# A change to a kernel

A Trainium2 kernel in raw Bass. Each change is traced through the code before it is run; then its result is given, and at the end why.

## The inputs

From the reference program:

~~~python
D_MODEL = 1024
BATCH = 1
SEQ = 1024
DEPTH = 1
N_MIXERS = 2
CHUNK = 64
NORM_EPS = 1e-6
ML_HEADS = 4
ML_QK_DIM = D_MODEL // (2 * ML_HEADS)
ML_V_DIM = D_MODEL // ML_HEADS
ML_QK_WIDTH = ML_HEADS * ML_QK_DIM
ML_V_WIDTH = ML_HEADS * ML_V_DIM
ML_PROJ = 2 * ML_QK_WIDTH + 2 * ML_V_WIDTH + 2 * ML_HEADS
ML_GATE_CAP = 15.0
GDN_K_HEADS = 8
GDN_V_HEADS = 16
GDN_HEAD_DIM = 128
GDN_KEY_WIDTH = GDN_K_HEADS * GDN_HEAD_DIM
GDN_VAL_WIDTH = GDN_V_HEADS * GDN_HEAD_DIM
GDN_CONV_DIM = 2 * GDN_KEY_WIDTH + GDN_VAL_WIDTH
GDN_CONV_WIDTH = 4
GDN_PROJ = GDN_CONV_DIM + GDN_VAL_WIDTH + 2 * GDN_V_HEADS
D_FF = ((8 * D_MODEL + 3 * 256 - 1) // (3 * 256)) * 256
N_ML_LAYERS = (DEPTH + N_MIXERS - 1) // N_MIXERS
N_GDN_LAYERS = DEPTH // N_MIXERS
kernel_name = 'hybrid_mlstm_gdn_adaln_block'
_drawn_inputs = setup_inputs
def setup_inputs(seed: int = 0) -> dict:
    key = jax.random.key(seed)
    ks = jax.random.split(key, 20)
    f32 = jnp.float32
    def nrm(k, shape, scale):
        return jax.random.normal(k, shape, f32) * scale
    x = nrm(ks[0], (BATCH, SEQ, D_MODEL), 1.0)
    c = nrm(ks[1], (BATCH, D_MODEL), 1.0)
    ada_w = nrm(ks[2], (DEPTH, D_MODEL, 6 * D_MODEL), 0.5 * D_MODEL ** -0.5)
    ada_b = nrm(ks[3], (DEPTH, 6 * D_MODEL), 0.02)
    ml_w_in = nrm(ks[4], (N_ML_LAYERS, D_MODEL, ML_PROJ), D_MODEL ** -0.5)
    i_bias = nrm(ks[5], (N_ML_LAYERS, ML_HEADS), 0.1)
    f_bias = jnp.linspace(3.0, 6.0, ML_HEADS, dtype=f32)[None, :] + nrm(ks[6], (N_ML_LAYERS, ML_HEADS), 0.1)
    ml_b_if = jnp.concatenate([i_bias, f_bias], axis=-1)
    ml_norm_w = 1.0 + nrm(ks[7], (N_ML_LAYERS, ML_V_WIDTH), 0.02)
    ml_w_out = nrm(ks[8], (N_ML_LAYERS, ML_V_WIDTH, D_MODEL), ML_V_WIDTH ** -0.5)
    gdn_w_in = nrm(ks[9], (N_GDN_LAYERS, D_MODEL, GDN_PROJ), D_MODEL ** -0.5)
    gdn_conv_w = nrm(ks[10], (N_GDN_LAYERS, GDN_CONV_WIDTH, GDN_CONV_DIM), GDN_CONV_WIDTH ** -0.5)
    gdn_a_log = jnp.log(jax.random.uniform(ks[11], (N_GDN_LAYERS, GDN_V_HEADS), f32, 1.0, 16.0))
    dt = jnp.exp(jax.random.uniform(ks[12], (N_GDN_LAYERS, GDN_V_HEADS), f32,
                                    math.log(1e-3), math.log(1e-1)))
    gdn_dt_bias = dt + jnp.log(-jnp.expm1(-dt))
    gdn_norm_w = 1.0 + nrm(ks[13], (N_GDN_LAYERS, GDN_HEAD_DIM), 0.02)
    gdn_w_out = nrm(ks[14], (N_GDN_LAYERS, GDN_VAL_WIDTH, D_MODEL), GDN_VAL_WIDTH ** -0.5)
    ffn_w_gate_up = nrm(ks[15], (DEPTH, D_MODEL, 2 * D_FF), D_MODEL ** -0.5)
    ffn_w_down = nrm(ks[16], (DEPTH, D_FF, D_MODEL), D_FF ** -0.5)
    final_norm_w = 1.0 + nrm(ks[17], (D_MODEL,), 0.02)
    return {'x': x, 'c': c, 'ada_w': ada_w, 'ada_b': ada_b,
            'ml_w_in': ml_w_in, 'ml_b_if': ml_b_if, 'ml_norm_w': ml_norm_w, 'ml_w_out': ml_w_out,
            'gdn_w_in': gdn_w_in, 'gdn_conv_w': gdn_conv_w, 'gdn_a_log': gdn_a_log,
            'gdn_dt_bias': gdn_dt_bias, 'gdn_norm_w': gdn_norm_w, 'gdn_w_out': gdn_w_out,
            'ffn_w_gate_up': ffn_w_gate_up, 'ffn_w_down': ffn_w_down, 'final_norm_w': final_norm_w}
def setup_inputs(seed=0):
    import zlib
    import numpy as np
    out = dict(_drawn_inputs(seed))
    spreads = {}
    factors = {}
    for name, (base, spread) in spreads.items():
        noise = np.random.default_rng([zlib.crc32(name.encode()), seed]).standard_normal(out[name].shape)
        drawn = base * np.exp(spread * noise) if base else spread * noise
        out[name] = jnp.asarray(drawn.astype(out[name].dtype))
    for name, factor in factors.items():
        out[name] = (out[name] * factor).astype(out[name].dtype)
    return out
~~~

## The kernel

This version passes the check below. Parts that the changes do not touch are left out, as marked.

~~~python
from contextlib import ExitStack
import concourse.bass as bass
from concourse import mybir
F32 = mybir.dt.float32
F32R = mybir.dt.float32r
ALU = mybir.AluOpType
ACT = mybir.ActivationFunctionType
P = 128
D = 1024
S = 1024
NT = S // P
KD = D // P
NH = 4
DK = 128
DV = 256
# ... lines 16 to 18 left out
HALF = 512
UW = 2 * D
EPS = 1e-6
CAP = 15.0
MASKED = 1e30
U_HEAD = 3
# ... lines 25 to 32 stand in the diff
    with ExitStack() as ctx:
        base = (nc.sbuf_base + 63) // 64 * 64
        ctx.enter_context(nc.sbuf_tensor("arena", [P, (212800 - 64) // 4], F32))
# ... lines 36 to 40 left out
        wH = at("wH", [P, 3, UW], 65536, F32R)
        wL = at("wL", [P, 3, UW], 90112, F32R)
# ... lines 43 to 46 left out
        hg = at("hg", [P, NT, D], G0)
        sc2 = at("sc2", [P, D], G0)
        sh2 = at("sh2", [P, D], G0 + 4096)
        hn2 = at("hn2", [P, 2, D], G0 + 8192)
# ... lines 51 to 63 left out
        acc = at("acc", [P, HALF], X0 + 28704)
        x2 = at("x2", [P, NT, D], X0)
        gb = at("gb", [P, D], X0 + 32768)
# ... lines 67 to 69 left out
        wg_raw = at("wg_raw", [P, KD, GATE_ROWS], X0 + 35072)
# ... lines 71 to 81 left out
        ones = at("ones", [P, P], Z0 + 11808)
        maskb = at("maskb", [P, P], Z0 + 12320)
        nwb = at("nwb", [P, DV], Z0 + 12832)
        brow = at("brow", [P, HALF], Z0 + 13856)
        adarow = at("adarow", [P, HALF], Z0 + 15904)
# ... lines 87 to 99 left out
        hrs = at("hrs", [P, NH * NT], Y0 + 1216)
# ... lines 101 to 114 left out
        AD = ctx.enter_context(nc.psum_tensor("AD", [P, HALF], F32))
        QK_BANKS = [O[0], O[1], ST[0], ST[1]]
        Y_BANKS = [OP[0], OP[1], DC, AD]
        XT_BANKS = [ST[0], ST[1], O[0], O[1]]
        MOD_BANKS = [DC, AD]
        GU_BANKS = [O[0], O[1], ST[0], ST[1]]
        def sem(name):
            return ctx.enter_context(nc.semaphore(name))
        c_in, bif_in, wg_in, b1_in = sem("c_in"), sem("bif_in"), sem("wg_in"), sem("b1_in")
        ada0_in = [sem(f"ada0_in{i}") for i in range(4)]
        x_in = [sem(f"x_in{i}") for i in range(NT)]
        x2_in = [sem(f"x2_in{i}") for i in range(4)]
        raw_in = sem("raw_in")
        ada_in = [sem(f"ada_in{i}") for i in range(2)]
        brow_in, rows_out, bc_in, nw_in, mod_out = (sem("brow_in"), sem("rows_out"), sem("bc_in"), sem("nw_in"),
                                                     sem("mod_out"))
        sc2_in, sh2_in, g1_in, g2_in, fw_in = sem("sc2_in"), sem("sh2_in"), sem("g1_in"), sem("g2_in"), sem("fw_in")
        out_done = sem("out_done")
        const_0, const_ok, ones_ok, rows_set = sem("const_0"), sem("const_ok"), sem("ones_ok"), sem("rows_set")
# ... lines 134 to 139 stand in the diff
        w_H, w_L, w_scaled = sem("w_H"), sem("w_L"), sem("w_scaled")
        wg_zero, wg_H, wg_L, gates_mm = sem("wg_zero"), sem("wg_H"), sem("wg_L"), sem("gates_mm")
        b15_ok, g_act, g_dve, rT_mm, rT_cp, thr_ok = (sem("b15_ok"), sem("g_act"), sem("g_dve"), sem("rT_mm"),
                                                      sem("rT_cp"), sem("thr_ok"))
        qk_mm, qk_ev, v_mm, v_ev, v_one = sem("qk_mm"), sem("qk_ev"), sem("v_mm"), sem("v_ev"), sem("v_one")
        masked, e_ok, st_mm, kwpt, qs_ok = sem("masked"), sem("e_ok"), sem("st_mm"), sem("kwpt"), sem("qs_ok")
        op_mm, th_ok, gate_ok = sem("op_mm"), sem("th_ok"), sem("gate_ok")
        o_mm, dc_mm, c_ok = sem("o_mm"), sem("dc_mm"), sem("c_ok")
# ... lines 148 to 154 stand in the diff
        def slot(k):
            return k % 3
        def unit_weights(k, width):
            return tuple(w[:, slot(k), :].rearrange("p (k n) -> p k n", n=width) for w in (wH, wL))
        def piece(t, i):
            return t[:, i * D:(i + 1) * D]
# ... lines 161 to 166 left out
        def _(sp):
            def load_unit(u, first=False):
                if not first:
                    sp.wait_ge(w_L, u * 2)
                src = w_units[u] if isinstance(u, int) else w_units[bass.ds(u, 1), :, :].rearrange("a p n -> (a p) n")
                sp.dma_start(raw[:], src).then_inc(raw_in, 16)
            sp.dma_start(craw[:], c_col).then_inc(c_in, 16)
            def ada_first_tile(k):
                if k >= 4:
                    sp.wait_ge(acc0_ok, KD * (k - 3))
                sp.dma_start(ada0[:, k % 4], ada_first[k]).then_inc(ada0_in[k % 4], 16)
            for t in range(NT):
                sp.dma_start(xin[:, t, :], x[t]).then_inc(x_in[t], 16)
                if t == 0:
                    sp.dma_start(b1[:], ada_first_b).then_inc(b1_in, 16)
# ... lines 182 to 184 left out
            sp.dma_start(wg_raw[:], w_gates).then_inc(wg_in, 16)
# ... lines 186 to 189 left out
            def ada_item(h, i, first):
                if not (first and i < 2):
                    sp.wait_ge(acc_ok, h * 16 + i - 1)
# ... lines 193 to 207 stand in the diff
                    sp.wait_ge(rows_out, 32)
                    m_src, s_src, n_src = scan_rows[0, 0:1, :], scan_rows[1, 0:1, :], norm_w[0:1, :]
                else:
                    sp.wait_ge(gate_ok, h * NT)
                    m_src, s_src = (scan_rows[i, bass.ds(h, 1), :] for i in range(2))
                    n_src = norm_w[bass.ds(h, 1), :]
                sp.dma_start(Mb[:], m_src.to_broadcast([P, S])).then_inc(bc_in, 16)
                sp.dma_start(sI[:], s_src.to_broadcast([P, S])).then_inc(bc_in, 16)
                sp.dma_start(nwb[:], n_src.to_broadcast([P, DV])).then_inc(nw_in, 16)
                ada_bias(h, 0, first)
                ada_item(h, 0, first)
                ada_item(h, 1, first)
                load_unit(h * 3 + 4)
                for i in range(2, 16):
# ... lines 222 to 230 stand in the diff
            sp.wait_ge(o_mm, NT * NH)
            sp.wait_ge(dc_mm, (NT - 1) * NH)
            sp.wait_ge(c_ok, (NT - 1) * NH)
            sp.wait_ge(e_ok, NT * NH)
            sp.wait_ge(kwpt, NT * NH)
            sp.wait_ge(qs_ok, (NT - 1) * NH)
            sp.wait_ge(ad_mm, 2 * NH)
# ... lines 238 to 243 stand in the diff
                sp.wait_ge(f_out, t + 1)
                sp.dma_start(out[t], x2[:, t, :]).then_inc(out_done, 16)
            sp.wait_ge(out_done, 16 * NT)
        @block.gpsimd
        def _(pool):
            nc.gpsimd.memset(ones[:], 1.0).then_inc(ones_ok, 1)
# ... lines 250 to 256 left out
                                    pattern=[[1, P]], channel_multiplier=-1).then_inc(const_ok, 1)
            pool.dma_start(bcol[0:NH, :], b_if[0:NH, :]).then_inc(bif_in, 16)
# ... lines 259 to 267 stand in the diff
                    pool.wait_ge(m_H, 2 * k + half + 1)
                    if k == 1 and half == 0:
                        pool.wait_ge(m_L, 2)
                    nc.gpsimd.tensor_tensor(hL[:, k, cols], xnT[:, k, cols], hH[:, k, cols].bitcast(F32),
                                            ALU.subtract).then_inc(m_L, 1)
            pool.wait_ge(acc0_ok, KD * KD)
            nc.gpsimd.memset(rows[0:GATE_ROWS, A_, :], 0.0).then_inc(rows_set, 1)
            nc.gpsimd.memset(row(DD), 0.0).then_inc(rows_set, 1)
# ... lines 276 to 282 stand in the diff
                    pool.dma_start(scan_rows[0], row(M_)).then_inc(rows_out, 16)
                pool.wait_ge(bc_in, h * 32 + 32)
                mv = Mb[:].rearrange("p (c l) -> p c l", l=P)
                nc.gpsimd.tensor_tensor(mv, mv, maskb[:].unsqueeze(1).to_broadcast([P, NT, P]),
                                        ALU.add).then_inc(masked, 1)
                pool.wait_ge(qk_ev, h * 4 + 4)
                for c in range(NT + 1):
                    if 1 <= c < NT:
                        if c >= 2:
                            pool.wait_ge(o_mm, h * NT + c - 1)
                        elif not first:
                            pool.wait_ge(o_mm, h * NT)
                        nc.gpsimd.tensor_tensor(qs[:, c % 2, :], qT[:, c * P:(c + 1) * P],
                                                sI[:, c * P:(c + 1) * P], ALU.mult).then_inc(qs_ok, 1)
                    if 1 <= c:
                        pool.wait_ge(hc_ok, h * NT + c)
                        pool.wait_ge(gate_ok, h * NT + c)
# ... lines 300 to 324 stand in the diff
            pool.wait_ge(y_g, 4 * NT)
            pool.dma_start(gb[:], mod_rows[6:8, :].rearrange("(o a) n -> o (a n)", o=1).to_broadcast([P, D])).then_inc(g2_in, 16)
            pool.wait_ge(g2_in, 16)
            def scale_down(u, g):
                pool.wait_ge(raw_in, u * 16 + 16)
                rv = raw[:].rearrange("p (f n) -> p f n", n=D)
                nc.gpsimd.tensor_tensor(rv, rv, gb[:].unsqueeze(1).to_broadcast([P, 2, D]),
                                        ALU.mult).then_inc(w_scaled, 1)
            scale_down(U_FF + 3, 0)
            with pool.Fori(1, NG - 1) as g:
# ... lines 335 to 337 left out
        def _(act):
            def split_H(u, k, free=None, pieces=(0, 1), down=None):
                for i in pieces:
# ... lines 341 to 346 left out
                    nc.scalar.copy(piece(wH[:, slot(k), :], i), piece(raw, i)).then_inc(w_H, 1)
# ... lines 348 to 354 left out
            def evac_xT(t, j):
                act.wait_ge(n_tr, 2 * t + j + 1)
                nc.scalar.copy(xnT[:, 4 * j:4 * j + 4, t * P:(t + 1) * P],
                               XT_BANKS[2 * (t % 2) + j][:].rearrange("p (k n) -> p k n", n=P)).then_inc(xT_ok[j], 1)
            for t in range(NT):
# ... lines 360 to 363 left out
                if t:
                    root(t - 1)
# ... lines 366 to 378 stand in the diff
                    act.wait_ge(xT_ok[0], NT)
                elif k == 4:
                    act.wait_ge(xT_ok[1], NT)
# ... lines 382 to 385 left out
                for half in range(2):
                    cols = slice(half * HALF, (half + 1) * HALF)
                    act.wait_ge(m_x, 2 * k + half + 1)
                    nc.scalar.copy(hH[:, k, cols], xnT[:, k, cols]).then_inc(m_H, 1)
# ... lines 390 to 397 left out
            def gates_scalar():
                act.wait_ge(b15_ok, 1)
                for j in range(2):
                    act.wait_ge(gates_mm, j + 1)
                    nc.scalar.activation(rows[0:GATE_ROWS, T_, j * HALF:(j + 1) * HALF], OP[j][0:GATE_ROWS, :],
                                         ACT.Tanh, bias=bcol15[0:GATE_ROWS, :], scale=1.0 / CAP).then_inc(g_act, 1)
# ... lines 404 to 410 left out
            def og_high(t):
                for j in range(2):
                    act.wait_ge(og_tr, 2 * t + j + 1)
                    nc.scalar.copy(hH[:, 4 * j:4 * j + 4, t * P:(t + 1) * P],
                                   og_banks(t)[j][:].rearrange("p (k n) -> p k n", n=P)).then_inc(og_H, 1)
            def head(h, first, last=False):
# ... lines 417 to 427 left out
                for t in range(NT):
                    act.wait_ge(v_mm, h * NT + t + 1)
                    nc.scalar.copy(va[:, t, 0:DV], OP[t % 2][:, 0:DV]).then_inc(v_ev, 1)
# ... lines 431 to 545 left out
        def _(dve):
# ... lines 547 to 553 left out
            def sum1(k, r0, r1):
                for r in range(r0, r1):
                    if r == 0:
                        dve.wait_ge(ada0_in[k % 4], 16 * (k // 4 + 1))
                        if k >= 2:
                            dve.wait_ge(mod1_mm, k - 1)
                        nc.vector.tensor_scalar(acc0[:, k % 2, :], ada0[:, k % 4, 0, :], cact[:, 0:1], None,
                                                ALU.mult).then_inc(acc0_ok, 1)
                    else:
                        dve.wait_ge(acc0_ok, k * KD + r)
                        nc.vector.scalar_tensor_tensor(acc0[:, k % 2, :], ada0[:, k % 4, r, :], cact[:, r:r + 1],
                                                       acc0[:, k % 2, :], ALU.mult, ALU.add).then_inc(acc0_ok, 1)
            def mod_column(k):
                dve.wait_ge(mod1_mm, k + 1)
                if k == 0:
                    dve.wait_ge(b1_ok, 1)
                cols = slice(2 * k, 2 * k + 2)
                nc.vector.tensor_tensor(mod1[:, cols], MOD_BANKS[k % 2][:, cols], b1[:, cols],
                                        ALU.add).then_inc(mod1_ok, 1)
# ... lines 573 to 580 left out
            def low(t):
                for j in range(2):
                    dve.wait_ge(n_H, 2 * t + j + 1)
                    cols = slice(t * P, (t + 1) * P)
                    nc.vector.tensor_tensor(hL[:, 4 * j:4 * j + 4, cols], ST[j][:].rearrange("p (k n) -> p k n", n=P),
                                            hH[:, 4 * j:4 * j + 4, cols].bitcast(F32), ALU.subtract).then_inc(n_L, 1)
            def norm1(t):
                inverse(t)
                if t not in POOL_X:
                    nc.vector.tensor_scalar(xin[:, t, :], xin[:, t, :], rstd[:, t:t + 1], None,
                                            ALU.mult).then_inc(n_hn, 1)
            def evac_xT(t):
                dve.wait_ge(n_tr, 2 * t + 2)
                nc.vector.tensor_copy(xnT[:, 4:8, t * P:(t + 1) * P],
                                      XT_BANKS[2 * (t % 2) + 1][:].rearrange("p (k n) -> p k n",
                                                                             n=P)).then_inc(xT_ok[1], 1)
            def low1(k, half):
                cols = slice(half * HALF, (half + 1) * HALF)
                dve.wait_ge(m_H, 2 * k + half + 1)
                nc.vector.tensor_tensor(hL[:, k, cols], xnT[:, k, cols], hH[:, k, cols].bitcast(F32),
                                        ALU.subtract).then_inc(m_L, 1)
            for t in range(NT + 1):
# ... lines 603 to 606 left out
                if t >= 3:
                    evac_xT(t - 3)
                if t == NT - 1:
                    dve.wait_ge(b1_in, 16)
                    b1_scale = b1[:].rearrange("p (k m) -> p k m", m=2)[:, :, 0:1]
# ... lines 612 to 626 stand in the diff
            sum1(1, 2, KD)
            mod_column(1)
            split_L(0, 0, pieces=(1,))
            sum1(2, 0, KD)
            mod_column(2)
            sum1(3, 0, KD)
            sum1(4, 0, KD)
            for k in range(3, KD):
                mod_column(k)
                if k + 2 < KD:
                    sum1(k + 2, 0, KD)
            dve.wait_ge(bif_in, 32)
            nc.vector.tensor_scalar(bcol15[:], bcol[:], 1.0 / CAP, None, ALU.mult).then_inc(b15_ok, 1)
            split_L(1, 1)
            def gates_rows():
                dve.wait_ge(g_act, 4)
                dve.wait_ge(rows_set, 4)
                nc.vector.tensor_tensor_scan(row(NB), row(MR), row(NL), 0.0, ALU.mult, ALU.add).then_inc(g_dve, 1)
                dve.wait_ge(g_dve, 1)
                nc.vector.scalar_tensor_tensor(row(A_), row(T_), CAP, row(NB), ALU.mult, ALU.add).then_inc(g_dve, 1)
                nc.vector.tensor_scalar(rows[0:NH, DD, P:S:P], rows[0:NH, NB, P - 1:S - 1:P], -1.0, None,
                                        ALU.mult).then_inc(g_dve, 1)
# ... lines 649 to 652 left out
                nc.vector.tensor_tensor(mp[0:NH, 1:NT], rows[0:NH, M_, P - 1:S - 1:P], rows[0:NH, DD, P:S:P],
                                        ALU.add).then_inc(rT_cp, 1)
                dve.wait_ge(rT_cp, 1)
                nc.vector.tensor_tensor(row(SI).rearrange("p (c l) -> p c l", l=P),
                                        mp[0:NH, :].unsqueeze(2).to_broadcast([NH, NT, P]),
                                        row(M_).rearrange("p (c l) -> p c l", l=P), ALU.subtract).then_inc(g_dve, 1)
                nc.vector.tensor_tensor(row(A_, 32, 32 + NH), row(NB), row(M_), ALU.subtract).then_inc(g_dve, 1)
            def gates_columns():
                dve.wait_ge(rT_mm, 1)
                for n, t in enumerate((aT, tT)):
                    ins = nc.vector.tensor_copy(t[:].rearrange("p (h c) -> p c h", h=NH),
# ... lines 664 to 669 stand in the diff
                                        ALU.add).then_inc(h_var, 1)
            def head_rstd(b):
                dve.wait_ge(h_sd, b + 1)
                nc.vector.reciprocal(four(hsd, 4 * b), four(hsd, 4 * b)).then_inc(h_rs, 1)
# ... lines 674 to 684 stand in the diff
                    cols = slice(t * P, (t + 1) * P)
                    nc.vector.tensor_tensor(hL[:, 4 * j:4 * j + 4, cols],
                                            og_banks(t)[j][:].rearrange("p (k n) -> p k n", n=P),
                                            hH[:, 4 * j:4 * j + 4, cols].bitcast(F32), ALU.subtract).then_inc(og_L, 1)
            def head(h, first, last=False):
                if first:
                    nc.vector.memset(va[:, :, DV:DV + 1], 1.0).then_inc(v_one, 1)
# ... lines 692 to 694 left out
                    split_L(h * 3 + 3, 0)
                    dve.wait_ge(thr_ok, 1)
# ... lines 697 to 702 stand in the diff
                    dve.wait_ge(e_ok, n + 1)
                    if c >= 2:
# ... lines 705 to 709 left out
                    nc.vector.tensor_scalar(kw[:, c % 2, :], ST[c % 2][:, P:2 * P], E[:, c % 2, P - 1:P], None, ALU.mult)
                    nc.vector.tensor_tensor(PT[:, c % 2, :], ST[c % 2][:, 0:P], E[:, c % 2, :],
                                            ALU.mult).then_inc(kwpt, 1)
                def state(c):
                    dve.wait_ge(dc_mm, h * (NT - 1) + c + 1)
                    if c == 0:
                        if not first:
                            dve.wait_ge(o_mm, h * NT)
                        nc.vector.tensor_copy(C[:], DC[:, 0:DV + 1]).then_inc(c_ok, 1)
                    else:
                        dve.wait_ge(c_ok, h * (NT - 1) + c)
                        e = (c + 1) * P - 1
                        nc.vector.scalar_tensor_tensor(C[:], C[:], sI[:, e:e + 1], DC[:, 0:DV + 1], ALU.mult,
                                                       ALU.add).then_inc(c_ok, 1)
                def divide(c):
# ... lines 725 to 731 left out
                    nc.vector.tensor_scalar(d, O[c % 2][:, DV:DV + 1], d, None, ALU.max).then_inc(den_ok, 1)
# ... lines 733 to 735 left out
                    if c >= 2:
                        dve.wait_ge(hg_ok, n - 1)
                        dve.wait_ge(hms_ok, n - 1)
                    elif not first:
                        dve.wait_ge(hg_ok, h * NT)
                        dve.wait_ge(hms_ok, h * NT)
                    nc.vector.tensor_scalar(hc[:, c % 2, :], O[c % 2][:, 0:DV], rden[:, c % 2:c % 2 + 1], None,
                                            ALU.mult).then_inc(hc_ok, 1)
                def gating(c):
# ... lines 745 to 748 left out
                    if c >= 2:
                        dve.wait_ge(hg_ok, n - 1)
                    elif not first:
                        dve.wait_ge(hg_ok, h * NT)
                    nc.vector.scalar_tensor_tensor(gate[:, c % 2, :], th[:, c % 2, :], 1.0, nwb[:], ALU.add,
                                                   ALU.mult).then_inc(gate_ok, 1)
                def ada_item(i):
                    n = h * 16 + i
                    dve.wait_ge(ada_in[i % 2], h * 128 + (i // 2) * 16 + 16)
                    k = i % KD
                    if not (first and i == 0):
                        dve.wait_ge(acc_ok, n)
                    if k == 0:
                        if not (first and i == 0):
                            dve.wait_ge(ad_mm, h * 2 + i // KD)
                        nc.vector.tensor_scalar(acc[:], ada[:, i % 2, :], cact[:, 0:1], None,
                                                ALU.mult).then_inc(acc_ok, 1)
# ... lines 766 to 776 stand in the diff
                    if c < NT:
                        weighted(c)
                    if c:
# ... lines 780 to 789 stand in the diff
                        if c == 5:
                            head_var(0)
                        if c == 6:
# ... lines 793 to 802 stand in the diff
            head(NH - 1, False, True)
            def y_tile(n):
                j, t = divmod(n, NT)
                if n == 0:
                    dve.wait_ge(g1_in, 16)
                    dve.wait_ge(hg_ok, NH * NT)
# ... lines 809 to 813 left out
                nc.vector.tensor_tensor(tmp[:, n % 2, :], Y_BANKS[n % 4][:, 0:DV], gb[:, j * DV:(j + 1) * DV],
                                        ALU.mult).then_inc(y_g, 1)
                dve.wait_ge(y_g, n + 1)
                cols = slice(j * DV, (j + 1) * DV)
# ... lines 818 to 826 stand in the diff
                    split_L(U_OUT + 2, 2)
            y_tile(NT - 1)
# ... lines 829 to 838 left out
            for t in range(NT + 2):
                if t < NT:
                    y_tile(3 * NT + t)
                if 1 <= t <= NT:
# ... lines 843 to 847 left out
                    nc.vector.scalar_tensor_tensor(hn2[:, (t - 1) % 2, :], x2[:, t - 1, :], rstd[:, i:i + 1], sc2[:],
                                                   ALU.mult, ALU.mult).then_inc(n_hn, 1)
                if t >= 2:
                    low(t - 2)
            def product(f_count, f, half):
# ... lines 853 to 857 left out
                nc.vector.tensor_tensor(stage[:, f, half * HALF:(half + 1) * HALF], sg[:, half, :],
                                        GU_BANKS[2 * half + 1][:], ALU.mult).then_inc(st_ok, 1)
            def act_low(f_count, f, half):
# ... lines 861 to 863 left out
                nc.vector.tensor_tensor(actL[:, f, cols], stage[:, f, cols], actH[:, f, cols].bitcast(F32),
                                        ALU.subtract).then_inc(a_L, 1)
# ... lines 866 to 904 left out
            def finish(t):
# ... lines 906 to 910 left out
                nc.vector.scalar_tensor_tensor(x2[:, t, :], x2[:, t, :], rstd[:, i:i + 1], fw[:], ALU.mult,
                                               ALU.mult).then_inc(f_out, 1)
# ... lines 913 to 919 left out
        def _(pe):
# ... lines 921 to 941 left out
            def mod_columns(k):
                pe.wait_ge(acc0_ok, KD * (k + 1))
                for m in range(2):
                    ins = nc.tensor.matmul(MOD_BANKS[k % 2][:, 2 * k + m:2 * k + m + 1],
                                           acc0[:, k % 2, m * P:(m + 1) * P], ones[:, 0:1], start=True, stop=True)
                ins.then_inc(mod1_mm, 1)
# ... lines 948 to 954 stand in the diff
                        for k in range(4):
                            ins = nc.tensor.transpose(XT_BANKS[2 * (t % 2) + j][:, k * P:(k + 1) * P],
# ... lines 957 to 960 left out
                pe.wait_ge(wg_L, 1)
                wg = [w[:, 2, 0:KD * P].rearrange("p (k n) -> p k n", n=P) for w in (wH, wL)]
                ws = unit_weights(0, 2 * DK)
                for k in range(KD):
# ... lines 965 to 968 left out
                    for half in range(2):
                        pe.wait_ge(m_L, 2 * k + half + 1)
                        hs = h_cols(half)(k)
                        last = k == KD - 1
                        for m in range(2):
                            ins = three(QK_BANKS[2 * half + m][:], tuple(w[:, k, m * DK:(m + 1) * DK] for w in ws),
                                        hs, k, k, last)
                            if last:
                                ins.then_inc(qk_mm, 1)
                        ins = three(OP[half][:], tuple(w[:, k, :] for w in wg), hs, k, k, last)
                        if last:
# ... lines 980 to 987 left out
            def row_transposes():
                pe.wait_ge(g_dve, 7)
                for c in range(NT):
                    ins = nc.tensor.transpose(AD[:, c * GATE_ROWS:(c + 1) * GATE_ROWS],
# ... lines 992 to 999 stand in the diff
                    elif t == 1:
                        pe.wait_ge(kwpt, NH * NT)
                    elif t == 2 and j == 1:
                        pe.wait_ge(hc_ok, NH * NT)
                    else:
                        pe.wait_ge(og_L, 2 * (t - 2) + j + 1)
                    for k in range(4):
                        ins = nc.tensor.transpose(og_banks(t)[j][:, k * P:(k + 1) * P],
                                                  hg[:, t, (4 * j + k) * P:(4 * j + k + 1) * P], ident[:])
                    ins.then_inc(og_tr, 1)
            def head(h, first, last=False):
                if first:
                    start()
                else:
                    pe.wait_ge(w_L, h * 6 + 2)
                    pe.wait_ge(hc_ok, h * NT)
# ... lines 1016 to 1021 stand in the diff
                    if t >= 2:
# ... lines 1023 to 1027 left out
                    project(OP[t % 2][:, 0:DV], h_tile(t),
# ... lines 1029 to 1035 left out
                wo = unit_weights(2, DV)
                for c in range(NT):
# ... lines 1038 to 1044 left out
                        pe.wait_ge(th_ok, n - 1)
                    else:
# ... lines 1047 to 1063 stand in the diff
                    if c == 0:
                        pe.wait_ge(v_ev, h * NT + NT)
                    if c >= 2:
                        pe.wait_ge(hc_ok, n - 1)
                    if c:
                        pe.wait_ge(qs_ok, h * (NT - 1) + c)
                        pe.wait_ge(c_ok, h * (NT - 1) + c)
                        nc.tensor.matmul(O[c % 2][:, 0:DV + 1], qs[:, c % 2, :], C[:], start=True, stop=False)
                    nc.tensor.matmul(O[c % 2][:, 0:DV + 1], PT[:, c % 2, :], va[:, c, :], start=(c == 0),
                                     stop=True).then_inc(o_mm, 1)
                    if c < NT - 1:
                        nc.tensor.matmul(DC[:, 0:DV + 1], kw[:, c % 2, :], va[:, c, :], start=True,
                                         stop=True).then_inc(dc_mm, 1)
            head(0, True)
            with pe.Fori(1, NH - 1) as h:
                head(h, False)
            head(NH - 1, False, True)
            def y_tile(n):
# ... lines 1082 to 1084 left out
                if j == 0:
                    pe.wait_ge(og_L, 2 * t + 2)
                if n >= 4:
                    pe.wait_ge(y_g, n - 3)
                else:
                    pe.wait_ge((th_ok, th_ok, c_ok, ad_ev)[n], (NH * NT, NH * NT, NH * (NT - 1), 2 * NH)[n])
# ... lines 1091 to 1096 stand in the diff
                    out_transposes(t + 2)
            for n in range(NT, 3 * NT):
# ... lines 1099 to 1103 left out
            def gate_up(f_count, k, between=(None, None)):
                ws = unit_weights(k, 2 * P)
                for half in range(2):
                    n = f_count * 2 + half
                    for m in range(2):
                        if half == 0 and between[m]:
                            between[m]()
                        if not isinstance(n, int) or n >= 2:
                            pe.wait_ge((sg_ok, st_ok)[m], n - 1)
                        if isinstance(n, int) and n < 2:
# ... lines 1114 to 1175 left out
    first = mods[[1, 0]].reshape(2, KD, P, KD, P).transpose(3, 2, 1, 0, 4).reshape(KD, P, KD, 2 * P)
# ... lines 1177 to 1197 left out
    args.append(nc.dram_tensor("mod_rows", (8, HALF), F32, kind="Internal").ap())
# ... lines 1199 to 1201 left out
~~~

## The check

Each version is built for the chip and then run in the instruction-level simulator with its race detector on. The run must end, and the outputs must be finite and agree with the reference within bounds. A version can fail by a data race, a semaphore race, a deadlock, NaN or inf, wrong values, a read of memory that it has not written, or a refusal by the build. The simulator fills memory that was never written with NaN and refuses most reads of bytes that still belong to an earlier tile.

## Change 1, to the kernel above

~~~diff
--- before.py
+++ after.py
@@ -25,8 +25,7 @@
 U_OUT = U_HEAD * NH
 U_FF = U_OUT + 4
 NU = U_FF + 3 * NG
-ADA_AT = (0, 2, 4, 6, 8, 11, 14, 16, 16)
-POOL_X = ()
+POOL_X = (2, 5)
 GATE_ROWS = 36
 def build(nc, x, c_col, ada_first, ada_first_b, ada_rest, ada_rest_b, w_units, w_gates, b_if, norm_w, final_w, out,
           scan_rows, mod_rows):
@@ -134,6 +133,7 @@
         c_act = sem("c_act")
         b1_ok, acc0_ok, mod1_mm, mod1_ok = sem("b1_ok"), sem("acc0_ok"), sem("mod1_mm"), sem("mod1_ok")
         xT_ok = [sem(f"xT_ok{j}") for j in range(2)]
+        n_hnp = sem("norm_scaled_pool")
         m_x, m_H, m_L, sc2_ok = sem("modulated"), sem("modulated_H"), sem("modulated_L"), sem("sc2_ok")
         n_ms, n_var, n_sd, n_rstd, n_hn, n_sh, n_tr, n_H, n_L = (
             sem(f"norm_{s}") for s in ("ms", "var", "sd", "rstd", "scaled", "shifted", "transposed", "H", "L"))
@@ -148,7 +148,8 @@
         den_ok, rden_ok, hc_ok, hms_ok, hg_ok = sem("den_ok"), sem("rden_ok"), sem("hc_ok"), sem("hms_ok"), sem("hg_ok")
         acc_ok, ad_mm, ad_ev = sem("acc_ok"), sem("ad_mm"), sem("ad_ev")
         h_var, h_sd, h_rs = sem("h_var"), sem("h_sd"), sem("h_rs")
-        og_n, og_tr, og_H, og_L = sem("og_n"), sem("og_tr"), sem("og_H"), sem("og_L")
+        og_n = [sem(f"og_n{i}") for i in range(2)]
+        og_tr, og_H, og_L = sem("og_tr"), sem("og_H"), sem("og_L")
         y_mm, y_g, y_ev = sem("y_mm"), sem("y_g"), sem("y_ev")
         gu_mm, sg_ok, st_ok, a_H, a_L = sem("gu_mm"), sem("sg_ok"), sem("st_ok"), sem("a_H"), sem("a_L")
         d_mm, d_ev, f_out = sem("d_mm"), sem("d_ev"), sem("f_out")
@@ -193,15 +194,15 @@
                 sp.dma_start(ada[:, i % 2, :],
                                ada_rest[bass.ds(h * 16 + i, 1), :, :].rearrange("a p n -> (a p) n")
                                if not first else ada_rest[i]).then_inc(ada_in[i % 2], 16)
+            def mod_store(n):
+                sp.wait_ge(ad_ev, n + 1)
+                sp.dma_start(mod_rows[bass.ds(n, 1), :] if not isinstance(n, int) else mod_rows[n:n + 1, :],
+                             adarow[0:1, :]).then_inc(mod_out, 16)
             def ada_bias(h, half, first):
                 if not (first and half == 0):
-                    sp.wait_ge(ad_mm, h * 2 + half)
+                    mod_store(h * 2 + half - 1)
                 sp.dma_start(brow[0:1, :], ada_rest_b[bass.ds(h * 2 + half, 1), :] if not first
                                else ada_rest_b[half:half + 1, :]).then_inc(brow_in, 16)
-            def mod_store(h, half, first):
-                sp.wait_ge(ad_ev, h * 2 + half + 1)
-                sp.dma_start(mod_rows[bass.ds(h * 2 + half, 1), :] if not first else mod_rows[half:half + 1, :],
-                               adarow[0:1, :]).then_inc(mod_out, 16)
             def head(h, first):
                 load_unit(h * 3 + 3)
                 if first:
@@ -222,9 +223,7 @@
                     ada_item(h, i, first)
                     if i == 12:
                         load_unit(h * 3 + 5)
-                        mod_store(h, 0, first)
                         ada_bias(h, 1, first)
-                mod_store(h, 1, first)
             head(0, True)
             with sp.Fori(1, NH) as h:
                 head(h, False)
@@ -238,6 +237,7 @@
             for i in range(4):
                 sp.dma_start(x2[:, 2 * i:2 * i + 2, :],
                              x[2 * i:2 * i + 2].rearrange("t p n -> p t n")).then_inc(x2_in[i], 16)
+            mod_store(2 * NH - 1)
             with sp.Fori(U_OUT + 3, NU) as u:
                 load_unit(u)
             for t in range(NT):
@@ -259,9 +259,14 @@
             pool.dma_start(bcol[32:32 + NH, :], b_if[NH:2 * NH, :]).then_inc(bif_in, 16)
             for t in POOL_X:
                 pool.wait_ge(n_rstd, t + 1)
-                pool.wait_ge(n_hn, t)
                 nc.gpsimd.tensor_scalar(xin[:, t, :], xin[:, t, :], rstd[:, t:t + 1], None,
-                                        ALU.mult).then_inc(n_hn, 1)
+                                        ALU.mult).then_inc(n_hnp, 1)
+            pool.wait_ge(wg_in, 16)
+            pool.wait_ge(wg_zero, 2)
+            wgH, wgL = (w[:, 2, 0:KD * P].rearrange("p (k n) -> p k n", n=P)[:, :, 0:GATE_ROWS] for w in (wH, wL))
+            nc.gpsimd.tensor_copy(wgH, wg_raw[:]).then_inc(wg_H, 1)
+            pool.wait_ge(wg_H, 1)
+            nc.gpsimd.tensor_tensor(wgL, wg_raw[:], wgH.bitcast(F32), ALU.subtract).then_inc(wg_L, 1)
             for k in range(1, KD):
                 for half in range(2):
                     cols = slice(half * HALF, (half + 1) * HALF)
@@ -276,7 +281,14 @@
             nc.gpsimd.memset(row(MR), 1.0).then_inc(rows_set, 1)
             pool.wait_ge(rows_set, 3)
             nc.gpsimd.memset(rows[0:NH, MR, 0:S:P], 0.0).then_inc(rows_set, 1)
-            def head(h, first):
+            def head_norm(t):
+                pool.wait_ge(h_rs, 2 * (t // 4) + 2)
+                pool.wait_ge(hg_ok, (NH - 1) * NT + t + 1)
+                hv = hg[:, t, :].rearrange("p (h v) -> p h v", h=NH)
+                rs = hrs[:].rearrange("p (h t) -> p t h", t=NT)[:, t, :]
+                nc.gpsimd.tensor_tensor(hv, hv, rs.unsqueeze(2).to_broadcast([P, NH, DV]),
+                                        ALU.mult).then_inc(og_n[1], 1)
+            def head(h, first, last=False):
                 if first:
                     pool.wait_ge(g_act, 5)
                     pool.dma_start(scan_rows[1], row(SI)).then_inc(rows_out, 16)
@@ -300,25 +312,23 @@
                         dst = (hg[:, c - 1, 0:DV] if first else hg[:, c - 1, bass.ds(h * DV, DV)])
                         nc.gpsimd.tensor_tensor(dst, hc[:, (c - 1) % 2, :], gate[:, (c - 1) % 2, :],
                                                 ALU.mult).then_inc(hg_ok, 1)
+                    if last and c == 7:
+                        head_norm(1)
             head(0, True)
-            with pool.Fori(1, NH) as h:
+            with pool.Fori(1, NH - 1) as h:
                 head(h, False)
+            head(NH - 1, False, True)
+            pool.wait_ge(mod_out, 16 * 2)
+            pool.dma_start(gb[:], mod_rows[0:2, :].rearrange("(o a) n -> o (a n)", o=1).to_broadcast([P, D])).then_inc(g1_in, 16)
+            for t in range(3, NT, 2):
+                head_norm(t)
             pool.wait_ge(mod_out, 16 * 2 * NH)
-            pool.dma_start(gb[:], mod_rows[0:2, :].rearrange("(o a) n -> o (a n)", o=1).to_broadcast([P, D])).then_inc(g1_in, 16)
-            pool.wait_ge(og_n, 2)
-            for t in range(2, NT):
-                pool.wait_ge(h_rs, 2 * (t // 4) + 2)
-                if t == 2:
-                    pool.wait_ge(hg_ok, NH * NT)
-                hv = hg[:, t, :].rearrange("p (h v) -> p h v", h=NH)
-                rs = hrs[:].rearrange("p (h t) -> p t h", t=NT)[:, t, :]
-                nc.gpsimd.tensor_tensor(hv, hv, rs.unsqueeze(2).to_broadcast([P, NH, DV]), ALU.mult).then_inc(og_n, 1)
             pool.wait_ge(og_tr, 2 * NT)
             pool.dma_start(sh2[:], mod_rows[2:4, :].rearrange("(o a) n -> o (a n)", o=1).to_broadcast([P, D])).then_inc(sh2_in, 16)
             pool.dma_start(sc2[:], mod_rows[4:6, :].rearrange("(o a) n -> o (a n)", o=1).to_broadcast([P, D])).then_inc(sc2_in, 16)
             pool.wait_ge(sh2_in, 16)
             for t in range(NT):
-                pool.wait_ge(n_hn, NT + t + 1)
+                pool.wait_ge(n_hn, NT - len(POOL_X) + t + 1)
                 nc.gpsimd.tensor_tensor(hn2[:, t % 2, :], hn2[:, t % 2, :], sh2[:], ALU.add).then_inc(n_sh, 1)
             pool.wait_ge(n_tr, 4 * NT)
             pool.dma_start(fw[:], final_w.to_broadcast([P, D])).then_inc(fw_in, 16)
@@ -366,13 +376,11 @@
                 if t >= 2:
                     evac_xT(t - 2, 0)
             root(NT - 1)
+            act.wait_ge(xT_ok[1], NT - 2)
             for t in range(NT - 2, NT):
-                evac_xT(t, 0)
+                for j in range(2):
+                    evac_xT(t, j)
             split_H(0, 0, pieces=(0,))
-            act.wait_ge(wg_in, 16)
-            act.wait_ge(wg_zero, 2)
-            wgH = wH[:, 2, 0:KD * P].rearrange("p (k n) -> p k n", n=P)
-            nc.scalar.copy(wgH[:, :, 0:GATE_ROWS], wg_raw[:]).then_inc(wg_H, 1)
             for k in range(KD):
                 act.wait_ge(mod1_ok, k + 1)
                 if k == 0:
@@ -612,15 +620,9 @@
                     nc.vector.tensor_scalar(b1_scale, b1_scale, 1.0, None, ALU.add).then_inc(b1_ok, 1)
                     dve.wait_ge(c_act, 1)
                     sum1(0, 0, 2)
-            sum1(0, 2, 4)
-            evac_xT(NT - 2)
-            sum1(0, 4, KD)
-            evac_xT(NT - 1)
+            sum1(0, 2, KD)
+            mod_column(0)
             split_L(0, 0, pieces=(0,))
-            mod_column(0)
-            dve.wait_ge(wg_H, 1)
-            wgH, wgL = (w[:, 2, 0:KD * P].rearrange("p (k n) -> p k n", n=P)[:, :, 0:GATE_ROWS] for w in (wH, wL))
-            nc.vector.tensor_tensor(wgL, wg_raw[:], wgH.bitcast(F32), ALU.subtract).then_inc(wg_L, 1)
             sum1(1, 0, 2)
             low1(0, 0)
             low1(0, 1)
@@ -664,6 +666,11 @@
                                                 AD[:, 0:NT * GATE_ROWS].rearrange("p (c r) -> p c r", r=GATE_ROWS)
                                                 [:, :, 32 * n:32 * n + NH])
                 ins.then_inc(rT_cp, 1)
+            def mod_row(n):
+                dve.wait_ge(ad_mm, n + 1)
+                if not (isinstance(n, int) and n == 0):
+                    dve.wait_ge(mod_out, n * 16)
+                nc.vector.tensor_copy(adarow[0:1, :], AD[0:1, :]).then_inc(ad_ev, 1)
             def head_var(b):
                 dve.wait_ge(hms_ok, (NH - 1) * NT + 4 * b + 4)
                 nc.vector.tensor_scalar(four(hvar, 4 * b), four(hms, 4 * b), 1.0 / DV, EPS, ALU.mult,
@@ -674,11 +681,11 @@
                 dve.wait_ge(h_rs, 2 * b + 1)
                 nc.vector.tensor_scalar(four(hrs, 4 * b), four(hsd, 4 * b), 0.5, None, ALU.mult).then_inc(h_rs, 1)
             def head_norm(t):
-                dve.wait_ge(h_rs, 2)
+                dve.wait_ge(h_rs, 2 * (t // 4) + 2)
                 dve.wait_ge(hg_ok, (NH - 1) * NT + t + 1)
                 hv = hg[:, t, :].rearrange("p (h v) -> p h v", h=NH)
                 rs = hrs[:].rearrange("p (h t) -> p t h", t=NT)[:, t, :]
-                nc.vector.tensor_tensor(hv, hv, rs.unsqueeze(2).to_broadcast([P, NH, DV]), ALU.mult).then_inc(og_n, 1)
+                nc.vector.tensor_tensor(hv, hv, rs.unsqueeze(2).to_broadcast([P, NH, DV]), ALU.mult).then_inc(og_n[0], 1)
             def og_low(t):
                 for j in range(2):
                     dve.wait_ge(og_H, 2 * t + j + 1)
@@ -697,6 +704,7 @@
                 else:
                     split_L(h * 3 + 2, 2)
                     split_L(h * 3 + 3, 0)
+                    mod_row(h * 2 - 1)
                 def weighted(c):
                     n = h * NT + c
                     dve.wait_ge(st_mm, n + 1)
@@ -766,11 +774,6 @@
                     else:
                         nc.vector.scalar_tensor_tensor(acc[:], ada[:, i % 2, :], cact[:, k:k + 1], acc[:],
                                                        ALU.mult, ALU.add).then_inc(acc_ok, 1)
-                def mod_row(half):
-                    dve.wait_ge(ad_mm, h * 2 + half + 1)
-                    if not (first and half == 0):
-                        dve.wait_ge(mod_out, h * 32 + half * 16)
-                    nc.vector.tensor_copy(adarow[0:1, :], AD[0:1, :]).then_inc(ad_ev, 1)
                 for c in range(NT + 1):
                     if 1 <= c < NT:
                         state(c - 1)
@@ -780,10 +783,10 @@
                         divide(c - 1)
                         gating(c - 1)
                     if c == 5:
-                        mod_row(0)
+                        mod_row(h * 2)
                     if c < NT:
-                        for i in range(ADA_AT[c], ADA_AT[c + 1]):
-                            ada_item(i)
+                        ada_item(2 * c)
+                        ada_item(2 * c + 1)
                     if c in (2, 4):
                         split_L(h * 3 + 4, 1, pieces=(c // 2 - 1,))
                     if last:
@@ -793,10 +796,9 @@
                             head_rstd(0)
                             head_norm(0)
                         if c == 7:
-                            head_norm(1)
+                            head_norm(2)
                 if last:
                     og_low(0)
-                mod_row(1)
             head(0, True)
             with dve.Fori(1, NH - 1) as h:
                 head(h, False)
@@ -818,9 +820,12 @@
                 nc.vector.tensor_tensor(x2[:, t, cols], x2[:, t, cols], tmp[:, n % 2, :], ALU.add).then_inc(y_ev, 1)
             head_var(1)
             og_low(1)
+            mod_row(2 * NH - 1)
             head_rstd(1)
             y_tile(0)
             for t in range(2, NT):
+                if t % 2 == 0 and t + 2 < NT:
+                    head_norm(t + 2)
                 og_low(t)
                 y_tile(t - 1)
                 if t == 5:
@@ -948,7 +953,10 @@
             def start():
                 pe.wait_ge(const_ok, 2)
                 for t in range(NT):
-                    pe.wait_ge(n_hn, t + 1)
+                    if t in POOL_X:
+                        pe.wait_ge(n_hnp, POOL_X.index(t) + 1)
+                    else:
+                        pe.wait_ge(n_hn, t + 1 - sum(i < t for i in POOL_X))
                     for j in range(2):
                         if t >= 2:
                             pe.wait_ge(xT_ok[j], t - 1)
@@ -992,8 +1000,17 @@
                                               rows[0:GATE_ROWS, A_, c * P:(c + 1) * P],
                                               ident[0:GATE_ROWS, 0:GATE_ROWS])
                 ins.then_inc(rT_mm, 1)
+            def ada_row(n):
+                pe.wait_ge(acc_ok, n * KD + KD)
+                pe.wait_ge(brow_in, n * 16 + 16)
+                if isinstance(n, int) and n == 0:
+                    pe.wait_ge(rT_cp, 2)
+                else:
+                    pe.wait_ge(ad_ev, n)
+                nc.tensor.matmul(AD[0:1, :], ones[:, 0:1], acc[:], start=True, stop=False)
+                nc.tensor.matmul(AD[0:1, :], ones[0:1, 0:1], brow[0:1, :], start=False, stop=True).then_inc(ad_mm, 1)
             def out_transposes(t):
-                pe.wait_ge(og_n, t + 1)
+                pe.wait_ge(og_n[t % 2], t // 2 + 1)
                 for j in range(2):
                     if t == 0:
                         pe.wait_ge(*((hc_ok, NH * NT - 1), (c_ok, NH * (NT - 1)))[j])
@@ -1016,6 +1033,7 @@
                     pe.wait_ge(kwpt, h * NT)
                     for i in range(4):
                         qk(h, i)
+                    ada_row(h * 2 - 1)
                 pe.wait_ge(w_L, h * 6 + 4)
                 wv = unit_weights(1, DV)
                 for t in range(NT):
@@ -1047,17 +1065,8 @@
                         pe.wait_ge(v_ev, h * NT + NT - 1 + c)
                     project(OP[c % 2][:, 0:DV], h_tile(c),
                             lambda k: tuple(w[:, k, :] for w in wo)).then_inc(op_mm, 1)
-                    if c in (4, NT - 1):
-                        half = c // 5
-                        pe.wait_ge(acc_ok, h * 16 + 8 * half + 8)
-                        pe.wait_ge(brow_in, h * 32 + 16 * half + 16)
-                        if first and half == 0:
-                            pe.wait_ge(rT_cp, 2)
-                        else:
-                            pe.wait_ge(ad_ev, h * 2 + half)
-                        nc.tensor.matmul(AD[0:1, :], ones[:, 0:1], acc[:], start=True, stop=False)
-                        nc.tensor.matmul(AD[0:1, :], ones[0:1, 0:1], brow[0:1, :], start=False,
-                                         stop=True).then_inc(ad_mm, 1)
+                    if c == 4:
+                        ada_row(h * 2)
                     if c == NT - 1 and last:
                         out_transposes(0)
                     pe.wait_ge(kwpt, n + 1)
@@ -1091,6 +1100,7 @@
                 ws = unit_weights(j % 3, DV)
                 project(Y_BANKS[n % 4][:, 0:DV], h_tile(t), lambda k: tuple(w[:, k, :] for w in ws)).then_inc(y_mm, 1)
             out_transposes(1)
+            ada_row(2 * NH - 1)
             for t in range(NT):
                 y_tile(t)
                 if t + 2 < NT:
~~~

### Trace

1. Hunks in order.
- `ADA_AT` goes; `POOL_X = (2, 5)`.
- `n_hnp` is added; `og_n` becomes two semaphores.
- SP: `mod_store(n)` moves into `ada_bias`; a last `mod_store(7)` follows the x2 loads.
- Pool: the x scaling increments `n_hnp`; the gate-weight split (`wg_raw`, `wH`/`wL` slot 2) arrives; `head_norm` covers odd t; `gb` is loaded after `mod_out` 32; the second `n_hn` count drops by 2.
- ACT: takes xT evacuations j=1 for t=6,7 and loses the wgH copy.
- DVE: loses those; `mod_row(n)` moves to the next head; two ada items per c; `head_norm` covers even t.
- PE: split waits in `start`, `ada_row(n)` at head start and c==4, `og_n[t % 2]`.

2. `n_hn` counts. DVE's `norm1` increments for t=0,1,3,4,6,7: six in all. PE waits 1 at t=0, 2 at t=1, `n_hnp` 1 at t=2, 3 at t=3 (4-1), 4 at t=4, `n_hnp` 2 at t=5, 5 at t=6 (7-2), 6 at t=7. All match. In the second norm Pool waits `NT - len(POOL_X) + t + 1` = 7 at t=0, the first increment after six. Pool's xin scaling waits `n_rstd` t+1, which follows the load and the mean square.

3. Does Pool's late scaling close a cycle? ACT evacuates t=2, j=0 at its t=4, after `root(3)`; Pool needs `n_rstd` 3, fed by `root(2)` at ACT's t=3. For t=5, ACT waits at its t=7 and `root(5)` ran at t=6. DVE evacuates 2 and 5 at its t=5 and t=8, later than the matching `inverse`. No cycle.

4. `xT_ok[1]`: DVE's loop reaches t=8, so it evacuates 0..5, six increments. ACT waits `xT_ok[1], NT - 2` = 6, then adds 7 and 8, so increments from two engines never mix at a wait. PE at t=7 needs 6 in each `xT_ok[j]`, not ACT's late ones. The wait for 8 at k==4 is met. PE reuses the same banks as `QK_BANKS` after `m_L` 1, which follows `m_H` 1, issued by ACT after both evacuations. The Trainium skill's PSUM page calls the ScalarE queue strict FIFO, and the passing `kw` write, which has no increment of its own before `kwpt`, relies on the same kind of completion. Closed.

5. Gate weights on Pool. `wg_raw` is waited by `wg_in` 16, the zeroed slot by `wg_zero` 2, and the subtract waits `wg_H` 1. Both operands are SBUF, as the Trainium skill's GPSIMD page requires. F32R outputs from Pool already occur in `hL`. PE still waits `wg_L` 1. The producer of `wg_zero` is in left-out lines. Later reuse of slot 2 must follow `gates_mm`, hence `wg_L`; the wait in `split_H` is left out too. The xin ops and this split stand before Pool's `m_H` loop and depend on nothing that the loop feeds.

6. DVE now runs `mod_column(0)` before `split_L(0, 0)`. It needs `mod1_mm` 1, from `acc0_ok` 8, given by `sum1(0, 2, KD)`. `acc0` slot 1 is free for `sum1(1,...)`, and `sum1(2)` waits `mod1_mm` 1. PE's `start` transposes need nothing after DVE's loop. Closed.

7. Ada chain, head 0. Items 0..7 run at c=0..3. At c=4 item 8 waits `ad_mm` 1; PE's `ada_row(0)` at c==4 needs `acc_ok` 8, `brow_in` 16, `rT_cp` 2. DVE's `weighted(4)` comes earlier in the same trip, so neither blocks the other. `mod_row(0)` at c==5 gives `ad_ev` 1. SP at i=12 waits `acc_ok` 11 (item 10, c=5), loads the unit whose `w_L` 10 came at c=4, then `mod_store(0)` waits `ad_ev` 1. Item 13 at c=6 therefore arrives.

8. Head 1. PE's `ada_row(1)` needs `acc_ok` 16, `brow_in` 32, `ad_ev` 1, all from head 0. DVE runs `split_L(5, 2)`, `split_L(6, 0)`, then `mod_row(1)`. Does unit 6 need PE beyond `ada_row`? It does: slot 0 is freed by the qk products, which precede it, and `load_unit(6)` is the first SP act of the head, but ACT splits unit 6 only after `v_mm` 10, from v tiles that PE runs after `ada_row(1)`; those tiles do not wait for `mod_row(1)`. `mod_row(1)` waits `ad_mm` 2 and `mod_out` 16, the store from head 0. SP's `ada_bias(1, 0)` waits `ad_ev` 2, then `brow` is rewritten; `ad_ev` 2 implies `ad_mm` 2, so the old row was read. Item 16 waits `ad_mm` 2. No cycle.

9. Last trips. In head 3: `ada_row(5)` and `ada_row(6)`, `mod_row(5)` and `mod_row(6)`, stores 5 and 6. PE then runs `out_transposes(1)` and `ada_row(7)`: `acc_ok` 64, `brow_in` 128, `ad_ev` 7. SP waits `ad_mm` 8 before x2 overwrites `acc`. DVE's `mod_row(7)` waits `mod_out` 112; `mod_store(7)` waits `ad_ev` 8. PE's `y_tile(3)` writes AD only after `ad_ev` 8. Consistent.

10. Can `mod_out` 32 be met by mixed increments? Store n is issued only after `mod_row(n)`, which waited `mod_out` 16n. One store is in flight at a time, so 32 means rows 0 and 1 have landed, as the Trainium skill's DMA page demands of a full count.

11. The early `gb` load: what lives at X0+32768..36864? `wg_raw` at X0+35072 is dead by then. The offsets of lines 67 to 69 are left out. Pool has waited `hc_ok` 32 and `gate_ok` 32, so DVE's ada items and PE's last outputs are over; `acc` ends at X0+30752, outside `gb`. No printed live buffer overlaps. `adarow`, read late by `mod_store(7)`, ends at Z0+17952; neighbours that y tiles write are not printed.

12. `og_n`. DVE gives t=0 at c=6, t=2 at c=7, t=4 and t=6 at loop t=2 and 4. Pool gives 1 in the last head, then 3, 5, 7. PE waits `og_n[t%2]` t//2+1: t=1 needs 1, t=2 needs 2, t=7 needs 4. Pool's `head_norm(1)` at c==7 waits `h_rs` 2 (DVE c=6) and `hg_ok` 26 (its own c=2), after `qs` for c=7 was issued. DVE's `head_norm(2)` waits `hg_ok` 27, done by Pool at c=3.

13. Tail order. DVE `og_low(1)` needs PE `out_transposes(1)`, hence Pool's row 1. `head_rstd(1)` precedes `y_tile(0)`, so Pool's t=5 gets `h_rs` 4. PE `out_transposes(4)` follows its `y_tile(2)`; DVE's `head_norm(4)` precedes `og_low(2)` and follows only `y_tile(0)`. That needs `g1_in`, which precedes Pool's norms, and x2, which needs `ad_mm` 8. For t=6, `head_norm(6)` follows DVE `y_tile(2)`; PE's `y_mm` for tile 2 precedes `out_transposes(4)`. `sh2` and `sc2` overwrite `hg` only after `og_tr` 16. Closed.

14. Weighing. No printed line gives a fault. The riskiest new access is the early `gb` load, closed by Pool's own waits on `hc_ok` and `gate_ok` and by `mod_out` 32; the residual risk is an unprinted alias there or near `adarow`, which would be a data race. Next is the delayed ada row, closed by `ad_ev` n on PE. The forecast is a pass.

Verdict before the run: it passes the check (chance of passing: 80 in 100).

### Result

The version passed the check.

## Why change 1 passed

A near version failed with a semaphore race:

~~~text
SemaphoreRace: PE (I-3528) waits for semaphore $153 norm_scaled >= 3, which can be met by Pool (I-463) (incremented it to 3) and also by DVE (I-1683) (incremented it to 4): on hardware the wait may pass after either.
~~~

From that version to this one:

~~~diff
--- before.py
+++ after.py
@@ -134,4 +134,5 @@
         b1_ok, acc0_ok, mod1_mm, mod1_ok = sem("b1_ok"), sem("acc0_ok"), sem("mod1_mm"), sem("mod1_ok")
         xT_ok = [sem(f"xT_ok{j}") for j in range(2)]
+        n_hnp = sem("norm_scaled_pool")
         m_x, m_H, m_L, sc2_ok = sem("modulated"), sem("modulated_H"), sem("modulated_L"), sem("sc2_ok")
         n_ms, n_var, n_sd, n_rstd, n_hn, n_sh, n_tr, n_H, n_L = (
@@ -259,7 +260,6 @@
             for t in POOL_X:
                 pool.wait_ge(n_rstd, t + 1)
-                pool.wait_ge(n_hn, t)
                 nc.gpsimd.tensor_scalar(xin[:, t, :], xin[:, t, :], rstd[:, t:t + 1], None,
-                                        ALU.mult).then_inc(n_hn, 1)
+                                        ALU.mult).then_inc(n_hnp, 1)
             pool.wait_ge(wg_in, 16)
             pool.wait_ge(wg_zero, 2)
@@ -329,5 +329,5 @@
             pool.wait_ge(sh2_in, 16)
             for t in range(NT):
-                pool.wait_ge(n_hn, NT + t + 1)
+                pool.wait_ge(n_hn, NT - len(POOL_X) + t + 1)
                 nc.gpsimd.tensor_tensor(hn2[:, t % 2, :], hn2[:, t % 2, :], sh2[:], ALU.add).then_inc(n_sh, 1)
             pool.wait_ge(n_tr, 4 * NT)
@@ -954,5 +954,8 @@
                 pe.wait_ge(const_ok, 2)
                 for t in range(NT):
-                    pe.wait_ge(n_hn, t + 1)
+                    if t in POOL_X:
+                        pe.wait_ge(n_hnp, POOL_X.index(t) + 1)
+                    else:
+                        pe.wait_ge(n_hn, t + 1 - sum(i < t for i in POOL_X))
                     for j in range(2):
                         if t >= 2:
~~~

The risky place is the scaling of x tiles 2 and 5 on Pool while DVE scales the others. In the near version Pool ran `pool.wait_ge(n_hn, t)` and then incremented `n_hn`. That wait holds Pool behind DVE's tiles 0 and 1, but nothing held DVE's `norm1(3)` behind Pool's tile 2. PE's wait for 3, meant for tile 2, could therefore be met by DVE's tile 3 while `xin[:, 2, :]` was still unscaled. The message names that wait, Pool's increment to 3 and DVE's to 4.

The passing version gives Pool `n_hnp`. PE waits `n_hnp` 1 and 2 for tiles 2 and 5, and `n_hn, t + 1 - sum(i < t for i in POOL_X)` gives 1, 2, 3, 4, 5, 6 for tiles 0, 1, 3, 4, 6, 7. Each count now has one engine behind it in this phase, so a value names a tile. The later wait drops by `len(POOL_X)`, to 7 at the first tile.

Before the change `POOL_X = ()` left DVE as the only incrementer. The deciding rule, that a wait must not be able to be met by one engine's increment and also, in its place, by another engine's increment that is unordered with it, is the message's; the code shows the missing order.

The trace in hindsight. Step 2 decided it: six `n_hn` increments from DVE, two `n_hnp` from Pool, each wait matched. It counted correctly but did not say that a shared semaphore would let tile 3 stand in for tile 2; steps 4 and 10 did ask the mixing question, for `xT_ok` and `mod_out`. Steps 3, 5 and 11 rest partly on left-out lines: where DVE calls `norm1`, who sets `wg_zero`, the dtype of `hL`, and the buffers beside `gb` and `adarow`. The run met no race or wrong value from the early `gb` load, from `adarow` or from the delayed ada row, which settles those doubts for the simulator; on a chip they are not run.

To carry over. When part of a loop's tiles moves to another engine, check whether both engines increment one semaphore and some wait has an increment it does not count that is ordered neither after the wait nor after the increments it counts; if so, a count no longer names a tile, and separate semaphores need every later wait on the old one recounted.
